# A change to a kernel

A Trainium2 kernel in raw Bass. Each change is traced through the code before it is run; then its result is given, and at the end why.

## The inputs

From the reference program:

~~~python
D_MODEL = 1024
BATCH = 1
SEQ = 512
DEPTH = 1
N_HEADS = 8
HEAD_DIM = 64
V_DIM = 2 * HEAD_DIM
QK_WIDTH = N_HEADS * 2 * HEAD_DIM
ATTN_WIDTH = N_HEADS * V_DIM
Q_BLOCK = 128
SSM_WIDTH = D_MODEL // 2
SSM_GROUP = 16
SSM_GROUPS = SSM_WIDTH // SSM_GROUP
SSM_STATE = 64
DT_MIN = 1e-3
DT_MAX = 1e-1
D_FF = 4 * D_MODEL
N_BUCKETS = 32
MAX_DISTANCE = 128
EPS = 1e-6
IN_WIDTH = 2 * QK_WIDTH + ATTN_WIDTH + SSM_WIDTH + 2 * D_MODEL
SPLITS = [QK_WIDTH, 2 * QK_WIDTH, 2 * QK_WIDTH + ATTN_WIDTH,
          2 * QK_WIDTH + ATTN_WIDTH + SSM_WIDTH,
          2 * QK_WIDTH + ATTN_WIDTH + SSM_WIDTH + D_MODEL]
kernel_name = 'hybrid_diffattn_s5_gated_block'
~~~

The reference program's inputs, by name, type and shape:

~~~text
x: float32 [1, 512, 1024]
g_mix: float32 [1, 1024]
w_in: float32 [1, 1024, 5632]
lambda_q1: float32 [1, 64]
lambda_k1: float32 [1, 64]
lambda_q2: float32 [1, 64]
lambda_k2: float32 [1, 64]
subln_g: float32 [1, 128]
rel_bias: float32 [32, 8]
ssm_a_re: float32 [1, 32, 64]
ssm_a_im: float32 [1, 32, 64]
ssm_log_dt: float32 [1, 32]
ssm_b_re: float32 [1, 32, 64, 16]
ssm_b_im: float32 [1, 32, 64, 16]
ssm_c_re: float32 [1, 32, 16, 64]
ssm_c_im: float32 [1, 32, 16, 64]
ssm_d: float32 [1, 512]
w_glu: float32 [1, 512, 2048]
w_out: float32 [1, 1024, 1024]
g_mlp: float32 [1, 1024]
w1: float32 [1, 1024, 4096]
w2: float32 [1, 4096, 1024]
g_final: float32 [1024]
~~~

## The kernel

This version passes the check below. Parts that the changes do not touch are left out, as marked.

~~~python
import math
from contextlib import ExitStack
import numpy as np
import concourse.bass as bass
from concourse import mybir
from concourse.alu_op_type import AluOpType as ALU
ACT = mybir.ActivationFunctionType
F32 = mybir.dt.float32
F32R = mybir.dt.float32r
P = 128
SEQ, D_MODEL = 512, 1024
N_HEADS, HEAD_DIM, V_DIM = 8, 64, 128
# ... lines 13 to 18 left out
TOK = SEQ // P
# ... lines 20 to 28 left out
RING = 4
U_SSM, U_V, U_GA, U_QK, U_GS, U_GLU, U_OUT, U_MLP = 0, 4, 12, 20, 36, 44, 52, 60
# ... lines 31 to 49 left out
def build(nc, x, g_mix, w_in, lambda_q1, lambda_k1, lambda_q2, lambda_k2, subln_g, rel_bias,
# ... lines 51 to 54 left out
    at = {"next": base}
    def sb(name, shape, dt=F32, offset=None):
        size = 4 * int(np.prod(shape[1:]))
        if offset is None:
            offset = at["next"]
            at["next"] += (size + 31) // 32 * 32
        at[name] = offset
        return nc.alloc_sbuf_tensor_at(name, list(shape), dt, offset=offset)
    def sem(name):
        return ctx.enter_context(nc.semaphore(name))
    ident = sb("ident", [P, P])
    hT_hi = sb("hT_hi", [P, KT, SEQ], F32R)
    hT_lo = sb("hT_lo", [P, KT, SEQ], F32R)
    raw = sb("raw", [P, RING, 1024])
    w_hi = sb("w_hi", [P, RING, 1024], F32R)
    w_lo = sb("w_lo", [P, RING, 1024], F32R)
    mixA = sb("mixA", [P, TOK, D_MODEL])
# ... lines 72 to 77 left out
    S = sb("S", [P, 2, PAIRS, CHUNKS])
# ... lines 79 to 95 left out
    rstd2 = sb("rstd2", [P, TOK])
# ... lines 97 to 102 left out
    osq = sb("osq", [P, V_DIM])
# ... lines 104 to 121 left out
    BL = sb("BL", [P, PAIRS, 2, CHUNK, SSM_GROUP], offset=at["mixA"])
# ... lines 123 to 127 left out
    taps = sb("taps", [P, UT, TAPS * SSM_GROUP], offset=at["S"])
    toep = sb("toep", [P, SSM_GROUPS, P], offset=at["BT"])
    u_pairs = sb("u_pairs", [P, PAIRS, CHUNK, SSM_GROUP], offset=at["u_sb"])
    y_rows = sb("y_rows", [P, TOK, PAIRS, 2, SSM_GROUP], offset=at["u_sb"])
    em = sb("em", [P, 2, PAIRS, CHUNKS // 2], offset=pt + 16384)
    rt = sb("rt", [P, 4, PAIRS * CHUNKS], offset=at["CL"])
    CLx = sb("CLx", [P, 2, PAIRS, CHUNK * SSM_GROUP], offset=at["u_sb"])
    Sx = sb("Sx", [P, 2, PAIRS, CHUNKS], offset=at["CL"] + 8192)
    y_sb = sb("y_sb", [P, CHUNK, PAIRS, SSM_GROUP], offset=at["CL"])
    y_nat = sb("y_nat", [P, TOK, SSM_WIDTH], offset=at["u_nat"])
    yg = sb("yg", [P, UT, SEQ], offset=at["CL"])
    mixS = sb("mixS", [P, TOK, D_MODEL], offset=at["V"])
    gT_hi = sb("gT_hi", [P, UT, SEQ], F32R, offset=at["qT"])
    gT_lo = sb("gT_lo", [P, UT, SEQ], F32R, offset=at["bias"])
    zt = sb("zt", [P, 2, SEQ], offset=at["Pm"] + 4096)
    x2 = sb("x2", [P, TOK, D_MODEL], offset=at["BT"])
    raw2 = sb("raw2", [P, RING, 1024], offset=at["u_sb"])
    T1_w = sb("T1_w", [P, 2, 1024], offset=at["UTc"])
    xg = sb("xg", [P, TOK, 512], offset=at["UTc"])
# ... lines 147 to 154 stand in the diff
    whole = sb("whole", [P, 2, SEQ], offset=at["CL"] + 12288)
    junk = sb("junk", [P, 512], offset=at["wT"])
    rows_rstd = sb("rows_rstd", [P, SEQ], offset=at["wT"] + 2048)
    ps = ctx.enter_context(nc.psum_tensor("ps", [P, 8, 512], F32))
    g1_col, g2_col, d_col = cols[:, 0:KT], cols[:, KT:2 * KT], cols[:, 2 * KT:2 * KT + UT]
    u_dram = nc.dram_tensor("u_dram", [SEQ, SSM_WIDTH], F32, kind="Internal").ap()
    y_dram = nc.dram_tensor("y_dram", [SEQ, SSM_WIDTH], F32, kind="Internal").ap()
    taps_dram = nc.dram_tensor("taps_dram", [SSM_WIDTH, TAPS * SSM_GROUP], F32, kind="Internal").ap()
    frow_dram = nc.dram_tensor("frow_dram", [N_HEADS, SKEW, BIAS_W], F32, kind="Internal").ap()
    x_in = [sem(f"x_in{t}") for t in range(TOK)]; cols_in = sem("cols_in"); x_again = sem("x_again")
    out_stored = sem("out_stored")
    raw2_in = [sem(f"raw2_in{i}") for i in range(RING)]
# ... lines 167 to 173 stand in the diff
    w_hi_done = sem("w_hi_done"); w_lo_done = sem("w_lo_done"); unit_used = sem("unit_used")
    ident_set = sem("ident_set"); tiles_set = sem("tiles_set")
    x_squared = sem("x_squared"); x_sq = sem("x_sq"); ms_sum = sem("ms_sum")
    scale_ready = sem("scale_ready"); x_rt = sem("x_rt"); x_rstd = sem("x_rstd"); x_scaled = sem("x_scaled")
    turned = sem("turned"); hT_hi_done = sem("hT_hi_done"); hT_lo_done = sem("hT_lo_done")
    u_ready = sem("u_ready"); u_copied = sem("u_copied")
    nat_ready = sem("nat_ready"); nat_copied = sem("nat_copied"); nat_added = sem("nat_added")
    gates_done = sem("gates_done"); zt_used = sem("zt_used")
    cols_turned = sem("cols_turned"); cols_copied = sem("cols_copied")
    prep = sem("prep"); lam_dots = sem("lam_dots"); args_ready = sem("args_ready")
    prm_ready = sem("prm_ready"); prm_copied = sem("prm_copied"); prep_act = sem("prep_act")
    prm_turned = sem("prm_turned")
    bb_done = sem("bb_done"); bb_spread = sem("bb_spread"); spread_set = sem("spread_set"); c_turned = sem("c_turned"); c_packed = sem("c_packed")
    u_stored = sem("u_stored"); u_loaded = sem("u_loaded"); u_paired = sem("u_paired"); ut_turned = sem("ut_turned"); ut_copied = sem("ut_copied")
    BL_done = sem("BL_done"); bt_turned = sem("bt_turned"); bt_copied = sem("bt_copied"); CL_done = sem("CL_done")
    taps_mm = sem("taps_mm"); taps_set = sem("taps_set"); taps_stored = sem("taps_stored"); toep_in = sem("toep_in")
    drive_mm = sem("drive_mm"); drive_read = sem("drive_read"); states_done = sem("states_done")
    CL_kept = sem("CL_kept"); CL_crossed = sem("CL_crossed"); S_turned = sem("S_turned")
    y_mm = sem("y_mm"); y_copied = sem("y_copied"); y_stored = sem("y_stored"); y_loaded = sem("y_loaded"); y_ordered = sem("y_ordered")
    y_turned = sem("y_turned"); gelu_done = sem("gelu_done")
    gT_hi_done = sem("gT_hi_done"); gT_lo_done = sem("gT_lo_done")
    qk_copied = sem("qk_copied")
    score_ready = sem("score_ready"); score_read = sem("score_read"); nmax_ready = sem("nmax_ready")
    exp_done = sem("exp_done"); att_step = sem("att_step"); wT_ready = sem("wT_ready")
    wT_copied = sem("wT_copied"); pv_done = sem("pv_done"); o_squared = sem("o_squared")
    o_gated = sem("o_gated"); rsub_step = sem("rsub_step"); mixed_done = sem("mixed_done")
    f_relu = sem("f_relu"); f_hi_done = sem("f_hi_done")
    f_sq = sem("f_sq"); f_lo_done = sem("f_lo_done"); out_ready = sem("out_ready"); gained = sem("gained")
    rows_gained = sem("rows_gained"); last_gained = sem("last_gained"); row2_ready = sem("row2_ready"); out_ready_hi = sem("out_ready_hi")
# ... lines 203 to 207 left out
    def unit_source(u):
        if u < U_V:
            return row_unit(w_in, 256 * u, COL_U)
        if u < U_GA:
            return row_unit(w_in, 256 * ((u - U_V) % 4), COL_V + 512 * ((u - U_V) // 4))
# ... lines 213 to 232 left out
    def raw_slot(m):
        return raw[:, m, :] if m < RING else raw2[:, m - RING, :]
    def raw_pair(m):
        return raw[:, 2 * m:2 * m + 2, :] if m < 2 else raw2[:, 2 * m - 4:2 * m - 2, :]
    B11, B12, B22, B21 = (raw_pair(m) for m in range(4))
    def raw_landed(eng, c, m, down):
        if m < RING:
            eng.wait_ge(raw_in[m], 16 * (U_MLP // RING + 2 * c + down + 1))
        else:
            eng.wait_ge(raw2_in[m - RING], 16 * (2 * c + down + 1))
# ... lines 243 to 262 left out
    def last_unit(c):
        if c < 2:
            return U_V + 4 * c + 3
# ... lines 266 to 275 left out
        return (B_SCORE, 5)[n % 2] + m
    def gate_bank(c, t):
        return (B_QK, B_Y)[t % 2] if c == 4 else t
    def ut_bank(n):
        return (6, 7, 4, 5)[n]
    def turn_y_bank(k):
        return (5, 6, 7, 4)[k]
    def turn_bank(g, k):
        if g == 2 and k >= 4:
            return k - 4
        return (B_T + k) % 8 if g == 0 else B_T + k % 4
    def wait_rows(eng, c, t):
        if t < TOK - 1:
            eng.wait_ge(nat_ready, (TOK - 1) * c + t + 1)
        else:
            eng.wait_ge(unit_used, last_unit(c) + 1)
    @block.sync
    def _(sp):
        for t in range(TOK):
            sp.dma_start(mixA[:, t, :], x[0, P * t:P * t + P, :]).then_inc(x_in[t], 16)
        def load_raw(u):
            if u >= RING:
                sp.wait_ge(w_lo_done, u - RING + 1)
            dst = raw[:, u % RING, :]
            src = unit_source(u)
            sp.dma_start(dst.rearrange("p (k n) -> p k n", k=src.shape[1]), src).then_inc(raw_in[u % RING], 16)
        def load_bias(h):
            if h >= 2:
                sp.wait_ge(score_read, 2 * TOK * (h - 1))
            else:
                sp.wait_ge(taps_mm, 1)
                sp.wait_ge(frow_done, 16)
            for p0 in range(0, P, SKEW):
                src = bass.AP(frow_dram.tensor, h * SKEW * BIAS_W + P - 1 - p0, [[BIAS_W - 1, SKEW], [1, SEQ]])
                sp.dma_start(bias[p0:p0 + SKEW, h % 2, :], src).then_inc(bias_in[h % 2], 16)
        for u in range(RING):
            load_raw(u)
        for src, dst in ((ssm_log_dt[0].rearrange("(i two) -> i two", two=2), dtt[:, 0, :]),
                         (ssm_a_re[0].rearrange("(i two) s -> i (two s)", two=2), prm[:, 0, :]),
                         (ssm_a_im[0].rearrange("(i two) s -> i (two s)", two=2), prm[:, 1, :])):
            sp.dma_start(dst, src).then_inc(prm_in, 16)
        for src, dst in ((bass.AP(subln_g.tensor, 0, [[0, P], [1, V_DIM]]), gsub[:, :]),
                         (bass.AP(lambda_q1.tensor, 0, [[0, P], [1, HEAD_DIM]]), lamv[:, 0, 0, :]),
                         (bass.AP(lambda_k1.tensor, 0, [[0, P], [1, HEAD_DIM]]), lamv[:, 0, 1, :]),
                         (bass.AP(lambda_q2.tensor, 0, [[0, P], [1, HEAD_DIM]]), lamv[:, 1, 0, :]),
                         (bass.AP(lambda_k2.tensor, 0, [[0, P], [1, HEAD_DIM]]), lamv[:, 1, 1, :]),
# ... lines 322 to 328 left out
            sp.dma_start(dst, src).then_inc(consts_in, 16)
# ... lines 330 to 364 left out
        for u in range(RING, U_MLP):
            load_raw(u)
            if u == U_V + 5:
# ... lines 368 to 385 left out
            if u == U_OUT:
# ... lines 387 to 389 left out
                sp.dma_start(gfin[:, :], bass.AP(g_final.tensor, 0, [[0, P], [1, D_MODEL]])).then_inc(gfin_in, 16)
        def load_block(m, src):
            landed = raw_in[m] if m < RING else raw2_in[m - RING]
            sp.dma_start(raw_slot(m).rearrange("p (k n) -> p k n", k=src.shape[1]), src).then_inc(landed, 16)
        for c in range(CHUNKS_FF):
            for n in range(UPS):
                if c == 0 and n < RING:
                    sp.wait_ge(w_lo_done, U_MLP + n - RING + 1)
                elif c == 0:
                    sp.wait_ge(y_turned, UT)
                else:
                    sp.wait_ge(t4_sum, 16 * c)
                    sp.wait_ge(w_lo_done, product_unit(c - 1, (2, 4, 5, 6)[n // 2], n % 2) + 1)
                load_block(n, up_source(c, n))
            if c:
                sp.wait_ge(w_lo_done, product_unit(c - 1, 3, 1) + 1)
            for i in range(2):
                sp.dma_start(T1_w[:, i, :].rearrange("p (k n) -> p k n", k=2), down_source(c, i)).then_inc(t1_in, 16)
            for m in range(UPS):
                sp.wait_ge(w_lo_done, up_unit(c, m) + 1)
# ... lines 410 to 415 left out
            sp.wait_ge(out_ready_hi, t + 1)
            sp.dma_start(out[0, P * t:P * t + P, :], x2[:, t, :]).then_inc(out_stored, 16)
        sp.wait_ge(out_stored, 16 * TOK)
    N_PRM, N_CONST, N_COLS = 3, 13, 3
    def last_half(t):
        return 1 if t < 2 else 0
    def half_cols(t, which):
        h = last_half(t) if which else 1 - last_half(t)
        return slice(512 * h, 512 * h + 512)
    def gain_rows(eng, mult, t, done):
        eng.wait_ge(plus_done, PLUS * LAST_FF + 7 + t)
        mult(xg[:, t, :], x2[:, t, half_cols(t, 1)], gfin[:, half_cols(t, 1)], ALU.mult).then_inc(done, 1)
    @block.gpsimd
    def _(pool):
        nc.gpsimd.memset(ident[:, :], 0.0).then_inc(ident_set, 1)
        nc.gpsimd.memset(eps_t[:, :], EPS).then_inc(tiles_set, 1)
        nc.gpsimd.memset(halfpi[:, :], math.pi / 2).then_inc(tiles_set, 1)
        pool.wait_ge(ident_set, 1)
        nc.gpsimd.affine_select(out=ident[:, :], in_=ident[:, :], compare_op=ALU.not_equal, fill=1.0,
# ... lines 435 to 441 stand in the diff
        pool.wait_ge(prm_turned, 1)
        pool.wait_ge(bb_done, 2)
        nc.gpsimd.memset(bbd[:, :, :, :], 0.0).then_inc(spread_set, 1)
        nc.gpsimd.memset(taps[:, :, 0:TAPS * SSM_GROUP - P], 0.0).then_inc(spread_set, 1)
        pool.wait_ge(u_loaded, 32)
        nc.gpsimd.tensor_copy(u_pairs[:, :, :, :], u_nat[:, :, :, :].rearrange("p t i h -> p i t h")).then_inc(u_paired, 1)
        pool.wait_ge(y_loaded, 16)
        for t in range(TOK):
            nc.gpsimd.tensor_copy(y_rows[:, t, :, :, :].rearrange("p i g h -> p g i h"),
                                  y_nat[:, t, :].rearrange("p (g i h) -> p g i h", g=2, i=PAIRS)).then_inc(y_ordered, 1)
        for c in range(CHUNKS_FF):
            pool.wait_ge(t1_in, 32 * (c + 1))
            for i in range(2):
                nc.gpsimd.dma_start(T1_w[:, i, :].rearrange("p (k n) -> p k n", k=2), down_source(c, 2 + i),
                                    accum_op=ALU.add).then_inc(t1_sum, 16)
            for i in range(2):
                raw_landed(pool, c, 2 + i, 1)
                nc.gpsimd.dma_start(raw_slot(2 + i).rearrange("p (k n) -> p k n", k=2), down_source(c, 4 + i),
                                    accum_op=ALU.add).then_inc(t3_sum, 16)
            pool.wait_ge(t3_sum, 32 * (c + 1))
            pool.wait_ge(w_lo_done, product_unit(c, 0, 1) + 1)
            nc.gpsimd.dma_start(B11, B12, accum_op=ALU.add).then_inc(t2_sum, 16)
# ... lines 464 to 466 left out
            pool.wait_ge(w_lo_done, product_unit(c, 1, 1) + 1)
            nc.gpsimd.dma_start(B21, B11, accum_op=ALU.add).then_inc(t4_sum, 16)
        pool.wait_ge(gfin_in, 16)
# ... lines 470 to 475 left out
        for t in range(2):
            pool.wait_ge(p7_joined, t + 1)
            pool.wait_ge(plus_done, PLUS * (LAST_FF - 1) + 9 + t)
            nc.gpsimd.tensor_tensor(x2[:, 2 + t, 0:512], x2[:, 2 + t, 0:512], whole[:, t, :],
                                    ALU.add).then_inc(c21_joined, 1)
# ... lines 481 to 483 left out
    def _(act):
# ... lines 485 to 487 left out
        nc.scalar.activation(osq[:, 0:1], eps_t[:, :], ACT.Sqrt)
# ... lines 489 to 491 left out
        for t in range(TOK):
            act.wait_ge(x_in[t], 16)
            nc.scalar.activation(V[:, t, :], mixA[:, t, :], ACT.Square,
# ... lines 495 to 501 left out
        def split_hi(u):
            if u >= N_UNITS:
                return
            act.wait_ge(raw_in[u % RING], 16 * (u // RING + 1))
            if u >= RING:
                act.wait_ge(unit_used, u - RING + 1)
            nc.scalar.activation(w_hi[:, u % RING, :], raw[:, u % RING, :], ACT.Identity).then_inc(w_hi_done, 1)
# ... lines 509 to 518 left out
        for u in range(U_SSM, U_V):
            split_hi(u + 2)
            if u == 0:
                act.wait_ge(prm_in, 16 * N_PRM)
# ... lines 523 to 532 left out
        for t in range(TOK):
            if t < TOK - 1:
                act.wait_ge(u_ready, t + 1)
            else:
                act.wait_ge(unit_used, U_V)
# ... lines 538 to 542 left out
        def copy_c():
            for ri in range(2):
                act.wait_ge(c_turned, ri + 1)
                for g2 in range(2):
                    rows = slice(64 * g2, 64 * g2 + 64)
# ... lines 548 to 554 left out
        def keep_cl():
            act.wait_ge(CL_done, 2)
            for g2 in range(2):
                rows = slice(64 * g2, 64 * g2 + 64)
# ... lines 559 to 566 left out
        for u in range(U_V, U_QK):
            split_hi(u + 2)
            c, last = (u - U_V) // 4, (u - U_V) % 4 == 3
            if u == U_V + 2:
# ... lines 571 to 573 left out
            if u == U_V + 4:
# ... lines 575 to 581 left out
            if last:
                for t in range(TOK):
# ... lines 584 to 587 left out
                    else:
                        if c == 2:
                            act.wait_ge(bt_turned, 2 * UT)
                        nc.scalar.activation(mixA[:, t, 512 * (c - 2):512 * (c - 1)], ps[:, t, :], ACT.Tanh,
# ... lines 592 to 621 left out
        def square_o(h):
            act.wait_ge(pv_done, TOK * (h + 1))
            for i in range(TOK):
# ... lines 625 to 627 left out
                nc.scalar.activation(osq[:, :], ps[:, B_O, P * i:P * i + P], ACT.Square,
# ... lines 629 to 714 left out
        def step_hi(g, src):
            act.wait_ge(unit_used, U_MLP + g - RING + 1)
            nc.scalar.activation(w_hi[:, g % RING, :], src, ACT.Identity).then_inc(w_hi_done, 1)
# ... lines 718 to 750 left out
        act.wait_ge(rstd_spread, 1)
# ... lines 752 to 814 left out
    @block.vector
    def _(dve):
        steps = [0]
        def link(ins):
            steps[0] += 1
            ins.then_inc(prep, 1)
        def settle():
            dve.wait_ge(prep, steps[0])
        TT, TS, STT = nc.vector.tensor_tensor, nc.vector.tensor_scalar, nc.vector.scalar_tensor_tensor
        def turn_lo(g, k, gain):
            dve.wait_ge(hT_hi_done, KT * g + k + 1)
            src, hi = ps[:, turn_bank(g, k), :], hT_hi[:, k, :].bitcast(F32)
            if gain is None:
                ins = TT(hT_lo[:, k, :], src, hi, ALU.subtract)
            else:
                ins = STT(out=hT_lo[:, k, :], in0=src, scalar=gain[:, k:k + 1], in1=hi,
                          op0=ALU.mult, op1=ALU.subtract)
            ins.then_inc(hT_lo_done, 1)
        for t in range(TOK):
            dve.wait_ge(x_rt, t + 1)
# ... lines 835 to 840 stand in the diff
        def prow(i):
            return prm[:, i, :]
        lo_next = [U_V]
        def split_lo(n=1):
            for _ in range(n):
                u = lo_next[0]
                lo_next[0] += 1
                if u == U_V:
                    dve.wait_ge(w_lo_done, U_V)
                dve.wait_ge(w_hi_done, u + 1)
                TT(w_lo[:, u % RING, :], raw[:, u % RING, :], w_hi[:, u % RING, :].bitcast(F32),
                   ALU.subtract).then_inc(w_lo_done, 1)
        def split_lo_to(u):
            split_lo(max(0, u - lo_next[0]))
        A_RE, A_IM, A_DT, TH, MAG, COS, SIN, TURNS, RED, ABS, LR, LI, DEN, T0, T1, CR, CI = range(17)
        dt_b = dtt[:, 1, :].unsqueeze(2).to_broadcast([PAIRS, 2, SSM_STATE])
        def by_group(i):
            return prow(i).rearrange("i (two s) -> i two s", two=2)
        dve.wait_ge(prep_act, 1)
        TT(by_group(A_DT), by_group(A_RE), dt_b, ALU.mult).then_inc(args_ready, 1)
        link(TT(by_group(TH), by_group(A_IM), dt_b, ALU.mult))
        settle()
        dve.wait_ge(consts_in, 16 * N_CONST)
# ... lines 864 to 866 left out
        for j in range(2):
            nc.vector.tensor_reduce(nlam[:, j:j + 1], lamv[:, j, 0, :], mybir.AxisListType.X,
                                    ALU.add).then_inc(lam_dots, 1)
        link(TS(gsub[:, :], gsub[:, :], (1.0 - LAM_INIT) * 0.5, None, ALU.mult))
# ... lines 871 to 874 left out
        link(TS(prow(TURNS), prow(TH), 1.0 / (2 * math.pi), BIG, ALU.mult, ALU.add))
        settle()
        link(TS(prow(TURNS), prow(TURNS), -BIG, None, ALU.add))
        settle()
        link(STT(out=prow(RED), in0=prow(TURNS), scalar=-C1, in1=prow(TH), op0=ALU.mult, op1=ALU.add))
        settle()
        link(STT(out=prow(RED), in0=prow(TURNS), scalar=-C2, in1=prow(RED), op0=ALU.mult, op1=ALU.add))
        settle()
        link(STT(out=prow(RED), in0=prow(TURNS), scalar=-C3, in1=prow(RED), op0=ALU.mult, op1=ALU.add))
        settle()
        TS(prow(RED), prow(RED), 3.1415925, -3.1415925, ALU.min, ALU.max).then_inc(args_ready, 1)
        dve.wait_ge(args_ready, 2)
        STT(out=prow(ABS), in0=prow(RED), scalar=-1.0, in1=prow(RED), op0=ALU.mult,
# ... lines 888 to 892 left out
        link(TT(prow(DEN), prow(T0), prow(T1), ALU.add))
# ... lines 894 to 899 left out
        link(TS(prow(LR), prow(LR), -1.0, None, ALU.add))
# ... lines 901 to 904 left out
        link(TT(prow(CR), prow(T0), prow(T1), ALU.add))
# ... lines 906 to 909 left out
        link(TT(prow(CI), prow(T0), prow(T1), ALU.subtract))
# ... lines 911 to 920 left out
        TS(frow[:, 0:512], ps[0:N_HEADS, 5, :], 1.0, None, ALU.mult).then_inc(frow_out, 1)
        TS(frow[:, 512:BIAS_W], ps[0:N_HEADS, 6, 0:BIAS_W - 512], 0.0, MASKED, ALU.mult, ALU.add).then_inc(frow_out, 1)
        link(TT(nlam[:, 0:1], nlam[:, 3:4], nlam[:, 2:3], ALU.subtract))
        settle()
        link(TS(nlam[:, 0:1], nlam[:, 0:1], -LAM_INIT, None, ALU.add))
# ... lines 926 to 934 left out
        TT(Bb[:, 0, :, :], bt[:, 0, :, :], bt[:, 1, :, :], ALU.subtract).then_inc(bb_done, 1)
        TT(Bb[:, 1, :, :], bt[:, 2, :, :], bt[:, 3, :, :], ALU.add).then_inc(bb_done, 1)
        def times(out_re, out_im, a_re, a_im, b_re, b_im, n):
# ... lines 938 to 943 left out
            link(TT(out_re, t[0], t[1], ALU.subtract))
            link(TT(out_im, t[2], t[3], ALU.add))
# ... lines 946 to 968 left out
        TT(BL[:, :, 0, :, :], BL[:, :, 0, :, :], bl_t[:, 0, :, :, :], ALU.subtract).then_inc(BL_done, 1)
# ... lines 970 to 973 left out
        TT(BL[:, :, 1, :, :], BL[:, :, 1, :, :], bl_t[:, 1, :, :, :], ALU.add).then_inc(BL_done, 1)
        dve.wait_ge(spread_set, 2)
        for ri in range(2):
            for g2 in range(2):
                rows, cols = slice(64 * g2, 64 * g2 + 64), slice(16 * g2, 16 * g2 + 16)
                TS(bbd[rows, ri, :, cols], Bb[rows, ri, :, :], 1.0, None, ALU.mult).then_inc(bb_spread, 1)
# ... lines 980 to 991 left out
        link(TT(CL[:, 0, :, :, :], CL[:, 0, :, :, :], cl_t[:, :, :, :], ALU.subtract))
# ... lines 993 to 997 left out
        STT(out=CL[:, 1, :, :, :], in0=CL[:, 1, :, :, :], scalar=-1.0, in1=cl_t[:, :, :, :],
            op0=ALU.mult, op1=ALU.subtract).then_inc(CL_done, 2)
        split_lo()
        link(TT(mag8[:, 0, :], M_MAG, M_MAG, ALU.mult))
        link(nc.vector.tensor_reduce(eye16[:, :], ident[:, :].rearrange("p (j h) -> p h j", h=SSM_GROUP),
                                     mybir.AxisListType.X, ALU.add))
        s_re, s_im = M_COS, M_SIN
        for lv in range(3):
            link(TT(pwt[:, 0, 0, :], s_re, s_re, ALU.mult))
            link(TT(pwt[:, 1, 0, :], s_im, s_im, ALU.mult))
            link(STT(out=pw[:, lv % 2, 1, :], in0=s_re, scalar=2.0, in1=s_im, op0=ALU.mult, op1=ALU.mult))
            settle()
            link(TT(pw[:, lv % 2, 0, :], pwt[:, 0, 0, :], pwt[:, 1, 0, :], ALU.subtract))
# ... lines 1011 to 1022 left out
        for lv in range(levels):
# ... lines 1024 to 1033 left out
            link(STT(out=q_im, in0=p_re, scalar=2.0, in1=p_im, op0=ALU.mult, op1=ALU.mult))
            settle()
            link(TT(E_re[:, :, n:2 * n], a, b, ALU.subtract))
            link(TT(q_re, pwt[:, 0, 0, :], pwt[:, 1, 0, :], ALU.subtract))
# ... lines 1038 to 1041 left out
            link(TT(E_im[:, :, n:2 * n], a, b, ALU.add))
# ... lines 1043 to 1047 left out
        TS(taps[:, :, own:], ps[:, B_S, :].rearrange("p (b n) -> p b n", b=UT), 1.0, None, ALU.mult).then_inc(taps_set, UT)
        dve.wait_ge(taps_set, UT)
        for b in range(UT):
            at0 = taps[:, b, own:own + SSM_GROUP]
            STT(out=at0, in0=eye16[:, :], scalar=d_col[:, b:b + 1], in1=at0, op0=ALU.mult,
                op1=ALU.add).then_inc(taps_set, 1)
        split_lo()
        dve.wait_ge(drive_mm, 2)
        flat = "p i c -> p (i c)"
        er, ei = E_re[:, :, :].rearrange(flat), E_im[:, :, :].rearrange(flat)
# ... lines 1058 to 1066 left out
        link(TT(t[0], t[0], t[1], ALU.add))
        link(TT(t[2], t[2], t[3], ALU.subtract))
        settle()
        for k in range(2):
            link(nc.vector.tensor_tensor_scan(t[2 * k + 1], decay[:, :, :].rearrange(flat), t[2 * k], 0.0,
                                              ALU.mult, ALU.add))
# ... lines 1073 to 1083 left out
        TT(S[:, 0, :, 1:], chunks(t[0]), chunks(t[2]), ALU.subtract).then_inc(states_done, 1)
        settle()
        TT(S[:, 1, :, 1:], chunks(t[1]), chunks(t[3]), ALU.add).then_inc(states_done, 1)
        def gate_a(c):
            for t in range(TOK):
                dve.wait_ge(nat_copied, TOK * (2 + c) + t + 1)
                g = mixA[:, t, 512 * c:512 * c + 512].rearrange("p (h v) -> p h v", v=V_DIM)
                STT(out=g, in0=g, scalar=1.0, in1=gsub[:, :].unsqueeze(1).to_broadcast([P, 4, V_DIM]),
                    op0=ALU.add, op1=ALU.mult).then_inc(gates_done, 1)
# ... lines 1093 to 1096 left out
        def pre(n):
# ... lines 1098 to 1103 left out
            for m in range(2):
                nc.vector.tensor_tensor_reduce(
                    out=Pm[:, n % 2, m, 0:L], in0=ps[:, score_bank(n, m), 0:L],
                    in1=bias[:, h % 2, SEQ - L:SEQ], scale=1.0, scalar=-3e38,
                    op0=ALU.add, op1=ALU.max, accum_out=mx[:, n % 2, m:m + 1]).then_inc(score_read, 1)
            dve.wait_ge(score_read, 2 * n + 2)
            TS(nmx[:, n % 2, :], mx[:, n % 2, :], -1.0, None, ALU.mult).then_inc(nmax_ready, 1)
        def post(n):
# ... lines 1112 to 1115 left out
            STT(out=cfac[:, n % 2, :], in0=rinv[:, n % 8, 1:2], scalar=sums[:, n % 2, 0:1], in1=nlam[:, 0:1],
                op0=ALU.mult, op1=ALU.mult).then_inc(att_step, 1)
            dve.wait_ge(att_step, 3 * n + 2)
            STT(out=Pm[:, n % 2, 0, 0:L], in0=Pm[:, n % 2, 1, 0:L], scalar=cfac[:, n % 2, :],
                in1=Pm[:, n % 2, 0, 0:L], op0=ALU.mult, op1=ALU.add).then_inc(att_step, 1)
        def gate_o(h):
            dve.wait_ge(o_squared, TOK * (h + 1))
            for i in range(TOK):
                n = TOK * h + i
                g = mixA[:, i, V_DIM * h:V_DIM * h + V_DIM]
                STT(out=g, in0=ps[:, B_O, P * i:P * i + P], scalar=rinv[:, n % 8, 0:1], in1=g,
# ... lines 1127 to 1143 left out
        def gate_s(c):
            for t in range(TOK):
                dve.wait_ge(nat_copied, TOK * (4 + c) + t + 1)
                g = mixS[:, t, 512 * c:512 * c + 512]
                TS(g, g, 0.25, 0.25, ALU.mult, ALU.add).then_inc(gates_done, 1)
        gate_s(0)
        split_lo_to(U_GS + 7)
        for k in range(UT):
            dve.wait_ge(gT_hi_done, k + 1)
            TT(gT_lo[:, k, :], yg[:, k, :], gT_hi[:, k, :].bitcast(F32), ALU.subtract).then_inc(gT_lo_done, 1)
        split_lo_to(U_GLU + 2)
        gate_s(1)
        for half in range(2):
            cols = slice(512 * half, 512 * half + 512)
            split_lo_to(U_GLU + 4 * half + 3)
            for t in range(TOK):
# ... lines 1160 to 1162 left out
                STT(out=mixS[:, t, cols], in0=zt[:, n % 2, :], scalar=1.0, in1=mixS[:, t, cols],
                    op0=ALU.add, op1=ALU.mult).then_inc(zt_used, 1)
# ... lines 1165 to 1179 left out
            for t in range(TOK):
                dve.wait_ge(nat_added, TOK * half + t + 1)
                for h in range(4 * half, 4 * half + 4):
                    hc = slice(V_DIM * h, V_DIM * h + V_DIM)
                    STT(out=mixA[:, t, hc], in0=mixA[:, t, hc], scalar=rsub[:, t, h:h + 1], in1=mixS[:, t, hc],
                        op0=ALU.mult, op1=ALU.add).then_inc(mixed_done, 1)
# ... lines 1186 to 1190 left out
        def add_chunk(c, index):
            for t in range(TOK):
                wait_rows(dve, c, t)
                cols = slice(512 * (c % 2), 512 * (c % 2) + 512)
                TT(x2[:, t, cols], x2[:, t, cols], ps[:, t, :], ALU.add).then_inc(nat_added, 1)
# ... lines 1196 to 1204 left out
        def step_lo(g, src):
            dve.wait_ge(w_hi_done, U_MLP + g + 1)
            TT(w_lo[:, g % RING, :], src, w_hi[:, g % RING, :].bitcast(F32), ALU.subtract).then_inc(w_lo_done, 1)
# ... lines 1208 to 1212 left out
        def relu_f(c, n):
            dve.wait_ge(unit_used, up_unit(c, n) + 1)
            dve.wait_ge(f_sq, max(0, UPS * c + n - 1))
            STT(out=fr[:, n % 2, :], in0=ps[:, up_bank(c, n), :], scalar=0.0, in1=rows_rstd[:, :],
                op0=ALU.max, op1=ALU.mult).then_inc(f_relu, 1)
        def f_lo(c, n):
            q, b = n // 2, (n // 2) % 2
            if n % 2 == 0:
                op, src = slice(A11, A11 + 1), fs[:, b, 0:1, 0:256]
            else:
                op, src = slice(A12, A22 + 1), fs[:, b, 1, :].rearrange("p (a t) -> p a t", a=2)
            dve.wait_ge(f_hi_done, 3 * (TILES * c + q) + n % 2 + 1)
            TT(fa_lo[:, op, q, :], src, fa_hi[:, op, q, :].bitcast(F32), ALU.subtract).then_inc(f_lo_done, 1)
        def sums_f(c, q):
# ... lines 1227 to 1231 left out
            TT(s1, a22, a21, ALU.subtract).then_inc(f_sum, 1)
            TT(s3, a11, a21, ALU.subtract).then_inc(f_sum, 1)
            dve.wait_ge(f_sum, done + 1)
            STT(out=s2, in0=s1, scalar=-1.0, in1=a11, op0=ALU.mult, op1=ALU.subtract).then_inc(f_sum, 1)
            dve.wait_ge(f_sum, done + 3)
            TT(s4, a12, s2, ALU.add).then_inc(f_sum, 1)
        def sums_lo(c, q):
            dve.wait_ge(f_hi_done, 3 * (TILES * c + q) + 3)
            TT(fa_lo[:, S1:S4 + 1, q, :], fsum[:, :, :], fa_hi[:, S1:S4 + 1, q, :].bitcast(F32),
               ALU.subtract).then_inc(f_lo_done, 1)
        def plus(c, j, t, row, side, before):
            product_done(dve, c, j, t)
            dve.wait_ge(plus_done, max(0, before))
            cols = slice(512 * side, 512 * side + 512)
            TT(x2[:, row, cols], x2[:, row, cols], ps[:, product_bank(c, j, t), :],
               ALU.subtract if j == 3 else ALU.add).then_inc(plus_done, 1)
# ... lines 1248 to 1264 left out
        def join_p1():
            for t in range(2):
                product_done(dve, LAST_FF, 0, t)
                dve.wait_ge(plus_done, PLUS * LAST_FF + 1 + t)
                TT(x2[:, t, 0:512], x2[:, t, 0:512], ps[:, t, :], ALU.add).then_inc(p1_joined, 1)
        def join_p6():
            for t in range(2):
                product_done(dve, LAST_FF, 2, t)
                dve.wait_ge(whole_set, t + 1)
                TT(whole[:, t, :], whole[:, t, :], ps[:, 2 + t, :], ALU.add).then_inc(p6_joined, 1)
            for t in range(2):
                dve.wait_ge(p6_joined, t + 1)
                dve.wait_ge(plus_done, PLUS * (LAST_FF - 1) + 7 + t)
                TT(x2[:, t, 512:1024], x2[:, t, 512:1024], whole[:, t, :], ALU.subtract).then_inc(c12_joined, 1)
        def join_p7():
            for t in range(2):
                product_done(dve, LAST_FF, 4, t)
                dve.wait_ge(c12_joined, t + 1)
                TT(whole[:, t, :], whole[:, t, :], ps[:, 4 + t, :], ALU.add).then_inc(p7_joined, 1)
            for t in range(2):
                dve.wait_ge(p7_joined, t + 1)
                dve.wait_ge(plus_done, PLUS * (LAST_FF - 1) + 4 + 2 * t)
                TT(x2[:, 2 + t, 512:1024], x2[:, 2 + t, 512:1024], whole[:, t, :], ALU.subtract).then_inc(c22_joined, 1)
        def row_rstd(t):
            dve.wait_ge(x_rt, TOK + 2 + t + 1)
            nc.vector.reciprocal(rstd[:, 2, t:t + 1], ms[:, 2, 1, t:t + 1]).then_inc(x_rstd, 1)
            dve.wait_ge(x_rstd, TOK + t + 1)
        def finish_row(t):
            row_rstd(t)
            cols = half_cols(t, 1)
            STT(out=x2[:, t, cols], in0=x2[:, t, cols], scalar=rstd[:, 2, t:t + 1], in1=gfin[:, cols],
                op0=ALU.mult, op1=ALU.mult).then_inc(out_ready_hi, 1)
        up_lo(0, 2)
        dve.wait_ge(x_sq, 2 * TOK + 1)
# ... lines 1299 to 1310 stand in the diff
        for c in range(CHUNKS_FF):
            for n in range(UPS):
                early = c == 0 and n < 2
                if n == 0 and c:
                    plus_p4(c - 1, 1)
                if n and not early and not (c == 0 and n == 2):
                    relu_f(c, n - 1)
                if n + 2 < UPS:
                    if not early:
                        up_lo(c, n + 2)
                else:
                    product_lo(c, 0, n + 2 - UPS)
                if c == 0 and n == 2:
                    for late in range(2):
                        relu_f(c, late)
                if not early:
                    for late in ((0, 1) if c == 0 and n == 2 else (n - 1,) if n else ()):
                        f_lo(c, late)
                        if late % 2:
                            sums_f(c, late // 2)
# ... lines 1331 to 1366 left out
        dve.wait_ge(gfin_in, 16)
# ... lines 1368 to 1375 left out
        TS(x2[:, 2, half_cols(2, 1)], xg[:, 2, :], rstd[:, 2, 2:3], None, ALU.mult).then_inc(out_ready_hi, 1)
        dve.wait_ge(gained, 3)
        TS(x2[:, 2, half_cols(2, 0)], x2[:, 2, half_cols(2, 0)], rstd[:, 2, 2:3], None, ALU.mult).then_inc(row2_ready, 1)
        row_rstd(3)
        dve.wait_ge(last_gained, 1)
        TS(x2[:, 3, half_cols(3, 1)], xg[:, 3, :], rstd[:, 2, 3:4], None, ALU.mult).then_inc(out_ready_hi, 1)
    @block.tensor
    def _(pe):
# ... lines 1384 to 1387 left out
        def col_mm(u, bank, ks):
            for k in ks:
                c = slice(P * k, P * k + P)
                mm = mm3(ps[:, bank, :], w_hi[:, u % RING, c], w_lo[:, u % RING, c],
                         hT_hi[:, k, :], hT_lo[:, k, :], k == 0, k == KT - 1)
            return mm
        def row_unit_mm(u, c, r, n_rows, hi, lo, ready, per_row, tiles=range(TOK)):
            if 0 in tiles:
                pe.wait_ge(w_lo_done, u + 1)
            for t in tiles:
                if r == 0:
                    nat_free(c, t)
                for k2 in range(2):
# ... lines 1401 to 1403 left out
                    wc = slice(512 * k2, 512 * k2 + 512)
                    tc_ = slice(P * t, P * t + P)
                    mm = mm3(ps[:, t, :], hi[:, k, tc_], lo[:, k, tc_], w_hi[:, u % RING, wc],
                             w_lo[:, u % RING, wc], r == 0 and k2 == 0, r == n_rows - 1 and k2 == 1)
# ... lines 1408 to 1436 left out
        def turn(g, ks, src, ready, count):
            pe.wait_ge(ready, count)
            for k in ks:
# ... lines 1440 to 1447 left out
                for t in range(TOK):
                    mm = nc.tensor.transpose(ps[:, turn_bank(g, k), P * t:P * t + P], src[:, t, P * k:P * k + P],
                                             ident[:, :])
                mm.then_inc(turned, 1)
        def turn_x(t, k):
            return nc.tensor.transpose(ps[:, turn_bank(0, k), P * t:P * t + P], mixA[:, t, P * k:P * k + P],
                                       ident[:, :])
        pe.wait_ge(ident_set, 2)
        for t in range(TOK):
            pe.wait_ge(x_scaled, t + 1)
            for k in range(KT - 1):
                mm = turn_x(t, k)
                if t == TOK - 1:
                    mm.then_inc(turned, 1)
            if t == 0:
                pe.wait_ge(cols_in, 16 * N_COLS)
                nc.tensor.transpose(ps[:, turn_bank(0, KT - 1), 0:2 * KT + UT], cols_nat[:, :],
                                    ident[0:2 * KT + UT, 0:2 * KT + UT]).then_inc(cols_turned, 1)
        pe.wait_ge(cols_copied, 1)
        for t in range(TOK):
# ... lines 1468 to 1480 stand in the diff
                if t == TOK - 1:
                    unit_done(mm)
                elif u == U_V - 1:
                    mm.then_inc(u_ready, 1)
        def turn_prm():
            pe.wait_ge(prm_ready, 1)
            pe.wait_ge(u_copied, 1)
            for n, row in enumerate((4, 5, 6, 15, 16)):
                mm = nc.tensor.transpose(ps[:, 4, PAIRS * n:PAIRS * n + PAIRS], prm[:, row, :],
                                         ident[0:PAIRS, 0:PAIRS])
            mm.then_inc(prm_turned, 1)
        def bias_row():
            pe.wait_ge(consts_in, 16 * N_CONST)
            pe.wait_ge(u_copied, 3)
            nc.tensor.matmul(ps[0:N_HEADS, 5, :], rb[:, :], oneh[:, 0:512], start=True, stop=True)
            nc.tensor.matmul(ps[0:N_HEADS, 6, 0:BIAS_W - 512], rb[:, :], oneh[:, 512:BIAS_W], start=True,
                             stop=True).then_inc(frow_mm, 1)
        def turn_c():
            for ri in range(2):
# ... lines 1500 to 1503 left out
                for ut in range(UT):
                    mm = nc.tensor.transpose(ps[:, 4 + ri, P * ut:P * ut + P],
                                             c_nat[:, ri, ut, :, :].rearrange("p a s -> p (a s)"), ident[:, :])
                mm.then_inc(c_turned, 1)
        def turn_u():
            pe.wait_ge(u_paired, 1)
            for n in range(UT):
# ... lines 1511 to 1516 left out
                for j in range(4):
                    mm = nc.tensor.transpose(ps[:, ut_bank(n), P * j:P * j + P], u_pairs[:, 4 * n + j, :, :].rearrange("p t h -> p (t h)"),
                                             ident[:, :])
                mm.then_inc(ut_turned, 1)
        def turn_bl(ri):
            pe.wait_ge(BL_done, ri + 1)
            for n in range(UT):
# ... lines 1524 to 1527 left out
                for j in range(4):
                    mm = nc.tensor.transpose(ps[:, B_S + n, P * j:P * j + P],
                                             BL[:, 4 * n + j, ri, :, :].rearrange("p t h -> p (t h)"), ident[:, :])
# ... lines 1531 to 1542 left out
        def drive():
            pe.wait_ge(bt_copied, 2 * UT)
            pe.wait_ge(taps_set, 1)
            for ri in range(2):
                for i in range(PAIRS):
                    for g2 in range(2):
                        half = slice(64 * g2, 64 * g2 + 64)
# ... lines 1550 to 1553 left out
        def readouts(b):
# ... lines 1555 to 1561 left out
            for i in range(4 * b, 4 * b + 4):
                for g2 in range(2):
                    half = slice(64 * g2, 64 * g2 + 64)
                    nc.tensor.matmul(ps[half, B_Y, P * (i % 4):P * (i % 4) + P], UTc[:, i, half],
                                     toep[:, 2 * i + g2, :], start=True, stop=False, tile_position=(0, 64 * g2))
                for g2 in range(2):
                    half = slice(64 * g2, 64 * g2 + 64)
# ... lines 1569 to 1571 left out
        def turn_y():
            pe.wait_ge(y_ordered, TOK)
            pe.wait_ge(y_copied, UT)
            for k in range(UT):
# ... lines 1576 to 1579 left out
                for t in range(TOK):
                    rows = y_rows[:, t, 4 * k:4 * k + 4, :, :].rearrange("p i g h -> p (i g h)")
                    mm = nc.tensor.transpose(ps[:, turn_y_bank(k), P * t:P * t + P], rows, ident[:, :])
                mm.then_inc(y_turned, 1)
        for u in range(U_V, U_QK):
            row_unit_mm(u, (u - U_V) // 4, (u - U_V) % 4, 4, hT_hi, hT_lo, None, 0)
            if u == U_V:
                turn_prm()
                bias_row()
            if u == U_V + 1:
                turn_c()
            if u == U_V + 3:
# ... lines 1592 to 1600 left out
        def qk_part(v, ks):
            u = U_QK + v
            if ks[0] == 0:
                pe.wait_ge(w_lo_done, u + 1)
# ... lines 1605 to 1615 left out
        def scores(n):
# ... lines 1617 to 1623 left out
            for m in range(2):
                rows = slice(HEAD_DIM * m, HEAD_DIM * m + HEAD_DIM)
# ... lines 1626 to 1628 left out
        def turn_w(n):
# ... lines 1630 to 1632 left out
            for j in range(n % TOK + 1):
                mm = nc.tensor.transpose(ps[:, B_WT, P * j:P * j + P], Pm[:, n % 2, 0, P * j:P * j + P],
                                         ident[:, :])
# ... lines 1636 to 1645 left out
        def gate_tile(t):
            nat_free(4, t)
            for r in range(4):
                u = U_GS + r
                pe.wait_ge(w_lo_done, u + 1)
                for k2 in range(2):
                    k = 2 * r + k2
                    tc_, wc = slice(P * t, P * t + P), slice(512 * k2, 512 * k2 + 512)
                    mm = mm3(ps[:, gate_bank(4, t), :], hT_hi[:, k, tc_], hT_lo[:, k, tc_], w_hi[:, u % RING, wc],
                             w_lo[:, u % RING, wc], k == 0, k == KT - 1)
# ... lines 1656 to 1679 left out
        for j in range(2):
            row_unit_mm(U_GS + 4, 5, 0, 4, hT_hi, hT_lo, None, 0, range(j, j + 1))
            pv(BLOCKS - 2 + j)
        turn_y()
        for u in range(U_GS + 4, U_GLU):
            row_unit_mm(u, 5, u - U_GS - 4, 4, hT_hi, hT_lo, None, 0, range(2, TOK) if u == U_GS + 4 else range(TOK))
        for u in range(U_GLU, U_OUT):
            n = u - U_GLU
            row_unit_mm(u, 6 + n // 2, n % 2, 2, gT_hi, gT_lo, gT_lo_done, 0)
            if n == 5:
                turn(1, range(0, 4), mixA, mixed_done, 16)
        for u in range(U_OUT, U_MLP):
            n = u - U_OUT
            if n == 1:
                row_unit_mm(u, 10, 1, 4, hT_hi, hT_lo, hT_lo_done, KT, range(0, 2))
                turn(1, range(4, 8), mixA, mixed_done, 32)
                row_unit_mm(u, 10, 1, 4, hT_hi, hT_lo, hT_lo_done, KT, range(2, TOK))
            else:
                row_unit_mm(u, 10 + n // 4, n % 4, 4, hT_hi, hT_lo, hT_lo_done, KT)
# ... lines 1699 to 1708 stand in the diff
            if c == 0 and n < 4:
                pe.wait_ge(hT_lo_done, 2 * KT + (3, 4, 5, 6)[n])
            elif c == 0:
                pe.wait_ge(f_relu, (0, 0, 0, 0, 1, 2, 5, 6)[n])
            elif n < 2:
                pe.wait_ge(plus_done, PLUS * (c - 1) + 9 + n)
            else:
                pe.wait_ge(f_relu, UPS * c + n - 1)
            for k in range(KT):
                if c == 0 and n == 0:
                    if k == 4:
                        turn(2, range(4, 8), x2, nat_added, 4 * TOK)
                    pe.wait_ge(hT_lo_done, 2 * KT + k + 1)
                w = slice(P * k, P * k + P)
                mm = mm3(ps[:, bank, :], w_hi[:, u % RING, w], w_lo[:, u % RING, w], hT_hi[:, k, :], hT_lo[:, k, :],
                         k == 0, k == KT - 1)
            unit_done(mm)
        def product(c, j):
            op = ORDER[j]
            if j:
                pe.wait_ge(f_lo_done, 3 * TILES * c + (11 if j == 1 else 12))
            for t in range(2):
                bank, rows = product_bank(c, j, t), slice(P * t, P * t + P)
# ... lines 1732 to 1751 left out
                for i in range(2):
                    u = product_unit(c, j, i)
                    if t == 0:
                        pe.wait_ge(w_lo_done, u + 1)
                    for k2 in range(2):
                        q, w = 2 * i + k2, slice(512 * k2, 512 * k2 + 512)
# ... lines 1758 to 1761 left out
                        mm = mm3(ps[:, bank, :], fa_hi[:, op, q, rows], fa_lo[:, op, q, rows],
                                 w_hi[:, u % RING, w], w_lo[:, u % RING, w], begins, ends and q == TILES - 1)
# ... lines 1764 to 1793 left out
~~~

## The check

Each version is built for the chip and then run in the instruction-level simulator with its race detector on. The run must end, and the outputs must be finite and agree with the reference within bounds. A version can fail by a data race, a semaphore race, a deadlock, NaN or inf, wrong values, a read of memory that it has not written, or a refusal by the build. The simulator fills memory that was never written with NaN and refuses most reads of bytes that still belong to an earlier tile.

## Change 1, to the kernel above

~~~diff
--- before.py
+++ after.py
@@ -147,8 +147,9 @@
     fa_hi = sb("fa_hi", [P, 7, TILES, 256], F32R, offset=at["mixA"])
     fa_lo = sb("fa_lo", [P, 7, TILES, 256], F32R, offset=at["S"])
     fr = sb("fr", [P, 2, SEQ], offset=at["mixA"] + 28672)
-    diag = sb("diag", [P, TOK, P], offset=at["mixA"] + 28672)
-    ones = sb("ones", [P, P], offset=at["mixA"] + 28672 + 2048)
+    diag_hi = sb("diag_hi", [P, TOK, P], F32R, offset=at["mixA"] + 28672)
+    diag_lo = sb("diag_lo", [P, TOK, P], F32R, offset=at["mixA"] + 28672 + 2048)
+    ones = sb("ones", [P, P], F32R, offset=at["osq"])
     fs = sb("fs", [P, 2, 2, SEQ], offset=at["CL"])
     gfin = sb("gfin", [P, D_MODEL], offset=at["CL"] + 8192)
     fsum = sb("fsum", [P, 4, 256], offset=at["CL"] + 12288)
@@ -167,7 +168,7 @@
     diag_set = sem("diag_set"); rstd_spread = sem("rstd_spread"); rows_rstd_set = sem("rows_rstd_set")
     f_sum = sem("f_sum"); t1_in = sem("t1_in"); t1_sum = sem("t1_sum"); t2_sum = sem("t2_sum"); t3_sum = sem("t3_sum"); t4_sum = sem("t4_sum"); plus_done = sem("plus_done"); whole_set = sem("whole_set"); p1_joined = sem("p1_joined"); p6_joined = sem("p6_joined")
     c12_joined = sem("c12_joined"); p7_joined = sem("p7_joined"); c22_joined = sem("c22_joined"); c21_joined = sem("c21_joined")
-    consts_in = sem("consts_in"); prm_in = sem("prm_in"); gfin_in = sem("gfin_in")
+    consts_in = sem("consts_in"); w0_part = sem("w0_part"); prm_in = sem("prm_in"); gfin_in = sem("gfin_in")
     frow_out = sem("frow_out"); frow_done = sem("frow_done"); frow_mm = sem("frow_mm")
     bias_in = [sem(f"bias_in{i}") for i in range(2)]
     raw_in = [sem(f"raw_in{i}") for i in range(RING)]
@@ -435,7 +436,10 @@
                                 base=0, pattern=[[-1, P]], channel_multiplier=1).then_inc(ident_set, 1)
         nc.gpsimd.memset(powers[:, 0, 0, :], 1.0).then_inc(tiles_set, 1)
         nc.gpsimd.memset(powers[:, 0, 1, :], 0.0).then_inc(tiles_set, 1)
-        for u in range(U_V):
+        pool.wait_ge(w_hi_done, 1)
+        wc = slice(512, 1024)
+        nc.gpsimd.tensor_tensor(w_lo[:, 0, wc], raw[:, 0, wc], w_hi[:, 0, wc].bitcast(F32), ALU.subtract).then_inc(w_lo_done, 1)
+        for u in range(1, U_V):
             pool.wait_ge(w_hi_done, u + 1)
             nc.gpsimd.tensor_tensor(w_lo[:, u % RING, :], raw[:, u % RING, :],
                                     w_hi[:, u % RING, :].bitcast(F32), ALU.subtract).then_inc(w_lo_done, 1)
@@ -835,6 +839,9 @@
             nc.vector.reciprocal(rstd[:, 0, t:t + 1], ms[:, 0, 1, t:t + 1]).then_inc(x_rstd, 1)
             dve.wait_ge(x_rstd, t + 1)
             TS(mixA[:, t, :], mixA[:, t, :], rstd[:, 0, t:t + 1], None, ALU.mult).then_inc(x_scaled, 1)
+        dve.wait_ge(w_hi_done, 1)
+        wc = slice(0, 512)
+        TT(w_lo[:, 0, wc], raw[:, 0, wc], w_hi[:, 0, wc].bitcast(F32), ALU.subtract).then_inc(w0_part, 1)
         dve.wait_ge(cols_copied, 1)
         for k in range(KT):
             turn_lo(0, k, g1_col)
@@ -1299,12 +1306,16 @@
         TT(ms[:, 1, 1, :], ms[:, 1, 0, :], ms[:, 1, 1, :], ALU.add).then_inc(ms_sum, 1)
         dve.wait_ge(mixed_done, 32)
         dve.wait_ge(turned, 2 * KT)
-        nc.vector.memset(ones[:, :], 1.0).then_inc(diag_set, 1)
+        TS(ones[:, :], ident[:, :], 0.0, 1.0, ALU.mult, ALU.add).then_inc(diag_set, 1)
         dve.wait_ge(x_rt, TOK + 1)
         nc.vector.reciprocal(rstd2[:, :], ms[:, 1, 1, :]).then_inc(scale_ready, 1)
         dve.wait_ge(scale_ready, 1)
         for t in range(TOK):
-            TS(diag[:, t, :], ident[:, :], rstd2[:, t:t + 1], None, ALU.mult).then_inc(diag_set, 1)
+            TS(diag_hi[:, t, :], ident[:, :], rstd2[:, t:t + 1], None, ALU.mult).then_inc(diag_set, 1)
+        for t in range(TOK):
+            dve.wait_ge(diag_set, 2 + t)
+            STT(out=diag_lo[:, t, :], in0=ident[:, :], scalar=rstd2[:, t:t + 1], in1=diag_hi[:, t, :].bitcast(F32),
+                op0=ALU.mult, op1=ALU.subtract).then_inc(diag_set, 1)
         up_lo(0, 3)
         dve.wait_ge(rstd_spread, 1)
         dve.wait_ge(rows_rstd_set, 1)
@@ -1468,13 +1479,18 @@
             mm = turn_x(t, KT - 1)
         mm.then_inc(turned, 1)
         for u in range(U_SSM, U_V):
-            pe.wait_ge(w_lo_done, u + 1)
+            if u == U_SSM:
+                pe.wait_ge(w0_part, 1)
+            else:
+                pe.wait_ge(w_lo_done, u + 1)
             for t in range(TOK):
                 if u == U_SSM:
                     pe.wait_ge(hT_lo_done, t + 1)
                 for k in (2 * u, 2 * u + 1):
                     if t == 0:
                         pe.wait_ge(hT_lo_done, k + 1)
+                    if k == 1 and t == 0:
+                        pe.wait_ge(w_lo_done, 1)
                     tc_, wc = slice(P * t, P * t + P), slice(512 * (k % 2), 512 * (k % 2) + 512)
                     mm = mm3(ps[:, B_S + t, :], hT_hi[:, k, tc_], hT_lo[:, k, tc_], w_hi[:, u, wc], w_lo[:, u, wc],
                              k == 0, k == KT - 1)
@@ -1699,10 +1715,11 @@
             if n == 6:
                 turn(2, range(0, 4), x2, nat_added, 3 * TOK)
         def spread_rstd():
-            pe.wait_ge(diag_set, 1 + TOK)
-            for t in range(TOK):
-                mm = nc.tensor.matmul(ps[:, 2, P * t:P * t + P], ones[:, :], diag[:, t, :], start=True, stop=True)
-            mm.then_inc(rstd_spread, 1)
+            pe.wait_ge(diag_set, 1 + 2 * TOK)
+            flat = "p t q -> p (t q)"
+            nc.tensor.matmul(ps[:, 2, :], ones[:, :], diag_hi[:, :, :].rearrange(flat), start=True, stop=False)
+            nc.tensor.matmul(ps[:, 2, :], ones[:, :], diag_lo[:, :, :].rearrange(flat), start=False,
+                             stop=True).then_inc(rstd_spread, 1)
         def up(c, n):
             u, bank = up_unit(c, n), up_bank(c, n)
             pe.wait_ge(w_lo_done, u + 1)
~~~

### Trace

1. The hunks in the diff's order.
- Allocations: `diag` becomes `diag_hi` and `diag_lo` (F32R, 2048 bytes each, at mixA+28672 and mixA+30720). `ones` becomes F32R and moves to `osq` (512 bytes).
- Semaphores: `w0_part` is added.
- Pool: unit 0's low part is computed for columns 512:1024 only, with `w_lo_done` +1. The loop then runs over units 1 to 3.
- Vector: after the last `x_scaled`, the low part of unit 0, columns 0:512, is computed with `w0_part` +1.
- Vector: `ones` is made from `ident`, followed by four `diag_hi` writes and four `diag_lo` writes on `diag_set`.
- PE: unit 0 waits on `w0_part`, then on `w_lo_done` before k=1.
- PE: `spread_rstd` uses two 512-column matmuls into bank 2.

2. Placement of the diagonals. `fa_hi` is 7*4*256*4 = 28672 bytes, so it ends where `diag_hi` begins. `fr` is 2*512*4 = 4096 bytes from mixA+28672, exactly the span of `diag_hi` plus `diag_lo`. Could `fr` be written while PE still reads `diag_lo`? Vector runs `dve.wait_ge(rstd_spread, 1)` before any `relu_f`, and the increment sits on the second matmul. The Trainium skill (TensorE page) says matmuls complete in program order, so this side closes. As for earlier users of the span, the old `ones` ended at +2560 of this region and the new `diag_lo` ends at +4096. The owner after `mixA` is in omitted lines. The old `fr` already took all 4096 bytes, though later in time, and the printed waits `mixed_done, 32` and `turned, 2 * KT` precede the new writes. All mixing reads of `mixA` and `mixS` are therefore over. Nothing printed conflicts.

3. `ones` on `osq`. ScalarE writes `osq` in `square_o(h)`, with `o_squared` waited by `gate_o(h)` as `TOK * (h + 1)`. For h=7 that is 32, and Vector runs `gate_o(7)` before the mixing and so before `ones`. The printed ScalarE writes are ordered before it. Any later `osq` use in omitted ScalarE lines cannot be judged.

4. Counting `diag_set`. `ones` gives 1, `diag_hi` for t=0..3 gives 2..5, and `diag_lo` gives 6..9. Vector waits 2, 3, 4, 5 for t=0..3. Value 2 needs `ones` and hi 0, value 5 needs hi 3. All increments come from Vector, a strict FIFO, and no low increment is issued before the four high ones. PE waits `1 + 2 * TOK` = 9, the total. The count agrees.

5. Legality and values. `ones` is 0*ident + 1 = 1 everywhere, from a finite `ident`. Each F32R operand is written by Vector under an F32R view, as `w_lo` is. The second source of the low part is `diag_hi` bitcast to F32, on the same partitions. The matmul is F32R against F32R with 512 moving columns, which fits one bank. The first matmul has start=True over all of bank 2 and the second start=False, so bits are set and it accumulates hi + lo. Each column sum has one non-zero term. The result is the high part plus the low part, so values hold up.

6. Unit 0 on PE. k=0 reads `w_lo[:, 0, 0:512]`, written by Vector before `w0_part` = 1. k=1, t=0 waits `w_lo_done` >= 1 and reads 512:1024, written by Pool. Later tiles follow in program order. For u=1 the wait is 2, for u=3 it is 4; Pool makes 1 + 3 = 4 increments. Vector's later `dve.wait_ge(w_lo_done, U_V)` with U_V = 4 is met by exactly these. No cycle appears: Vector's new subtraction adds only a wait for `w_hi_done` 1 from ScalarE, and the printed body of `split_hi(0)` waits only on `raw_in[0]`.

7. Who else relied on `w_lo_done` meaning all of unit 0 has been consumed? In `load_raw`: `if u >= RING: sp.wait_ge(w_lo_done, u - RING + 1)`. For u=4 this waits for 1, then the DMA writes `raw[:, 0, :]`, all 1024 columns. Before the change, the increment to 1 came from the Pool instruction that read all of `raw[:, 0, :]`. Now that Pool instruction reads only 512:1024.
The subtraction that reads `raw[:, 0, 0:512]` is Vector's `TT(w_lo[:, 0, wc], raw[:, 0, wc], ...)`, which signals `w0_part` alone. The only printed wait on `w0_part` is PE's. Is there a chain from PE back to SP before unit 4 is loaded? `load_raw` has no `unit_used` wait, only `w_lo_done`.

8. Does `w_lo_done` >= 1 imply the Vector read some other way? Pool's first increment depends on `w_hi_done` 1, `ident_set` and its own memsets; none is made by Vector. Pool may finish while Vector is still scaling `mixA`, because Vector reaches its half only after `x_rt` and `x_rstd` for t=3 and a 1024-column multiply. So the overwrite can really come first.

9. Could the omitted SP lines 330 to 364, ahead of the loop, supply an order? They cannot make SP wait, before `load_raw(4)`, on anything after unit 3, because ScalarE runs `split_hi(u + 2)` for u=2 inside the SSM loop, needing `raw_in[0]` = 32 from `load_raw(4)`, before it copies `u`. A wait on `u_copied` or `frow_out` at that point would deadlock the passing code. An earlier Vector signal past the new TT, such as `hT_lo_done`, is possible only in unseen lines; none is printed.

10. The other reused slots. `w_hi[:, 0, :]` is rewritten by `split_hi(4)` after `unit_used` >= 1. PE finishes unit 0 only after `w0_part`, so Vector's read of `w_hi` is ordered. `w_lo[:, 0, :]` for unit 4 is written by Vector after `w_hi_done` 5 and so after the same chain. `split_hi(4)` waits for the DMA itself, so it cannot protect `raw`. For u=5, `raw[:, 1, :]` is still read whole by Pool before `w_lo_done` reaches 2. Only slot 0's first half is open.

11. Weighing. The diagonal part closes on counts, flags and extents. The split of unit 0 leaves Vector's read of `raw[:, 0, 0:512]` unordered with SP's DMA of unit 4 into the same bytes. This is an ordinary data race, expected early in the run, before any value check. The remaining doubt lies in the omitted SP lines.

Verdict before the run: it fails with a data race (chance of passing: 14 in 100).

### Result

The version failed with a data race.

~~~text
RaceCondition: Single-core race (core 0)
WRITE(raw_52) without proper synchronization with prior op READ(raw_52) which is DVE instruction #9, but this WRITE is only synchronized with DVE instructions through #2. The current op is SDMA packets on HWDGE queue of SP (qSPDynamicHW) engines 0,1,2,3,4,5,6,7,8,9,10,11,12,13,14,15 (#24 on engine 0).
Prior Instruction I-1894 : DVE TensorTensor wait:S[w_hi_done]>=1 out=[dt.float32r@w_lo_54_set:[[4096, 128], [1, 512]]] in=[dt.float32@raw_52_set:[[4096, 128], [1, 512]], dt.float32@w_hi_53_set:[[4096, 128], [1, 512]]] op=AluOpType.subtract  update:S[w0_part]++1
Current Instruction I-169 :  SP DMACopy wait:S[w_lo_done]>=1 out=[dt.float32@raw_52_set:[[4096, 128], [512, 2], [1, 512]]] in=[dt.float32@in_w_in_set+2048:[[5632, 128], [720896, 2], [1, 512]]] queue=qSPDynamicHW mode=Copy oob_is_err=True cce_op=AluOpType.bypass single_packet=False ant_dge_precooked=True  update:S[raw_in0]+=16
~~~

## Trying a fix

Step 7 found it. `I-169` is `load_raw(4)`, passing on `w_lo_done` >= 1; `I-1894`, Vector instruction #9 (four reciprocals and four scalings precede it), reads `raw[:, 0, 0:512]` and raises only `w0_part`. The DMA must also wait for `w0_part`.

~~~diff
--- before.py
+++ after.py
@@ -298,4 +298,6 @@
             if u >= RING:
                 sp.wait_ge(w_lo_done, u - RING + 1)
+            if u == RING:
+                sp.wait_ge(w0_part, 1)
             dst = raw[:, u % RING, :]
             src = unit_source(u)
~~~

Unit 4's DMA now follows both subtractions that read slot 0, Pool's by `w_lo_done` and Vector's by `w0_part`. The Vector read needs the four input rows and `w_hi_done` 1, nothing from unit 4, so no cycle appears. `w0_part` has one increment and waits for 1 only. The remaining risk is a fault later in the run that the race hid: `ones` on `osq`, or the span of `diag_lo`, whose other users partly stand in left-out lines. Chance of passing: 88 in 100.

The patched version passed the check.

The run confirms that the added wait closes the race and that no later fault in the check was hidden; the patched version was not run on a chip. The patch cures the fault with one added wait, and both halves of the split stay. Since SP runs its instructions in order, the wait also holds back the DMAs that SP issues after unit 4's. A wait for `w0_part` on Pool before its unit 0 subtraction would be another place; it was not run, and it would order Pool's half after Vector's.

## Why change 1 failed

A write into a reused buffer must be ordered after every read of the old contents; the rule comes from the message and the code. Before the change, Pool's one subtraction read all of slot 0 and then raised the count, which made it a true sign that the slot was free.

A chip could be harmed. The Trainium skill (the architecture page) says engines run in parallel and synchronize only through semaphores, so unit 4's bytes could enter unit 0's low part; that outcome is not run.

The trace in hindsight. The forecast was right. Step 7 decided it, by asking which reads `w_lo_done` = 1 still covers once `w0_part` carries Vector's half. Step 8 looked at the direct waits of Pool's first increment. The message adds that the DMA is ordered after Vector's instructions through #2, by a route that it does not name, and this stops short of #9. Step 9 rested on left-out SP lines. The result settles that doubt: nothing there orders the read before the DMA. The pass of the patched version settles, for the simulator, the doubts of steps 2 and 3 about unseen users of the diagonals' bytes and of `osq`, since it keeps both placements.

To carry over. When part of an instruction's work moves to another engine with its own semaphore, list every wait on the old semaphore, including the DMA that refills the source buffer. Check that each still covers all the reads it used to stand for.
